# A change to a kernel

A Trainium2 kernel in Tile for eight cores. Each change is traced through the code before it is run; then its result is given, and at the end why.

## The inputs

From the reference program:

~~~python
D_MODEL = 1024
BATCH = 1
SEQ = 512
DEPTH = 1
PLE_DIM = 256
ROPE_THETA = 500000.0
EPS = 1e-6
NEG_INF = -1e30
MIX_WIDTH = D_MODEL
MLA_V_DIM = 64
MLA_NOPE_DIM = 64
MLA_ROPE_DIM = 32
MLA_QK_DIM = MLA_NOPE_DIM + MLA_ROPE_DIM
MLA_WIDTH = MIX_WIDTH // 2
MLA_HEADS = MLA_WIDTH // MLA_V_DIM
MLA_Q_RANK = 3 * D_MODEL // 8
MLA_KV_RANK = 4 * MLA_V_DIM
Q_BLOCK = 128
DIL_HEAD_DIM = 64
DIL_WIDTH = MIX_WIDTH - MLA_WIDTH
DIL_HEADS = DIL_WIDTH // DIL_HEAD_DIM
DIL_ROT_DIM = DIL_HEAD_DIM // 4
DIL_PATTERNS = ((128, 1), (512, 4), (2048, 16))
IN_SPLITS = (MLA_Q_RANK, MLA_KV_RANK, MLA_ROPE_DIM, DIL_WIDTH, DIL_WIDTH, DIL_WIDTH)
IN_WIDTH = sum(IN_SPLITS)
PEER_KEYS = 128
PEER_EXPERTS = PEER_KEYS * PEER_KEYS
PEER_HEADS = 8
PEER_QDIM = 128
PEER_HALF = PEER_QDIM // 2
PEER_TOPK = 16
PEER_CHUNK = 128
kernel_name = "hybrid_mla_dilswa_peer_encoder"
_first_inputs = setup_float32
_narrow_inputs = setup_float32
~~~

The reference program's inputs, by name, type and shape, before any split over the cores:

~~~text
x: bfloat16 [1, 512, 1024]
p: bfloat16 [1, 1, 512, 256]
g_mix: bfloat16 [1, 1024]
w_in: bfloat16 [1, 1024, 2208]
g_cq: bfloat16 [1, 384]
w_uq: bfloat16 [1, 384, 768]
g_ckv: bfloat16 [1, 256]
w_ukv: bfloat16 [1, 256, 1024]
g_out_mla: bfloat16 [1, 512]
g_out_dil: bfloat16 [1, 512]
w_out: bfloat16 [1, 1024, 1024]
g_ffn: bfloat16 [1, 1024]
w_peer_q: bfloat16 [1, 1024, 1024]
peer_keys1: bfloat16 [1, 128, 64]
peer_keys2: bfloat16 [1, 128, 64]
peer_u: bfloat16 [1, 16384, 1024]
peer_v: bfloat16 [1, 16384, 1024]
g_ple: bfloat16 [1, 1024]
w_ple_gate: bfloat16 [1, 1024, 1024]
w_ple_proj: bfloat16 [1, 256, 1024]
g_final: bfloat16 [1024]
~~~

## The kernel

This version passes the check below. Parts that the changes do not touch are left out, as marked.

~~~python
import numpy as np
import ml_dtypes
import concourse.bass as bass
from concourse import mybir
BF = mybir.dt.bfloat16
HF = mybir.dt.float16
F32 = mybir.dt.float32
I32 = mybir.dt.int32
ACT = mybir.ActivationFunctionType
ALU = mybir.AluOpType
AX = mybir.AxisListType
EPS = 1e-6
ALL = ("core_a", "core_b", "hbm")
GROUPS = [list(range(8))]
NEG = -30000.0
def input_shard_spec():
    return {
# ... lines 18 to 23 stand in the diff
    }
def _mult(d):
    d = np.abs(d)
    c = (d <= 64).astype(np.float32)
    c += ((d % 4 == 0) & (d <= 256)).astype(np.float32)
    c += (d % 16 == 0).astype(np.float32)
    return c
def _rope_t(seq, rot):
    inv = 500000.0 ** (-np.arange(0, rot, 2, dtype=np.float32) / rot)
    ang = (np.arange(seq, dtype=np.float32)[:, None] * inv[None, :].astype(np.float32)).T
    c, s = np.cos(ang), np.sin(ang)
    return np.concatenate([c, c], 0), np.concatenate([-s, s], 0)
def kernel(tc, ins, outs):
    nc = tc.nc
    out = outs[0]
    bf = ml_dtypes.bfloat16
    pidx = np.arange(128)
    def pack(parts):
        cols, offs, o = [], {}, 0
        for nm, a in parts:
            a = np.ascontiguousarray(a).view(np.uint16).reshape(128, -1)
            cols.append(a)
# ... lines 46 to 52 stand in the diff
    cm, sm = _rope_t(512, 32)
    cd, sd = _rope_t(512, 16)
    qs = 96.0 ** -0.5
# ... lines 56 to 79 stand in the diff
    ropeo_d = nc.inline_tensor(ropeo.astype(np.float32), name="c_ro")
    x, w_in, out_t = ins["x"], ins["w_in"], out
    order = {mybir.EngineType.PE, mybir.EngineType.Activation, mybir.EngineType.DVE}
    with (tc.sbuf_pool(name="cst", bufs=1) as cp, tc.psum_pool(name="psum", bufs=1) as pp,
          tc.manual_schedule(engines=order)):
        nc.scalar.preload_act_table_set("natural_log_exp_and_others")
        SYNC = mybir.DependencyInfo(mybir.DependencyClass.Sync, mybir.DependencyReason.SCHED_ONLY)
        def ps(shape, dt, tag, name):
# ... lines 88 to 94 stand in the diff
        gcol = cp.tile([128, 37], F32, name="gcol")
        hT = cp.tile([128, 8, 64], F32, name="hT")
        xnT = cp.tile([128, 8, 64], HF, name="xnT")
        pproj = cp.tile([128, 8, 64], F32, name="pproj")
        halves = cp.tile([128, 128], BF, name="halves")
        ones = cp.tile([128, 128], BF, name="ones")
        iotaM = cp.tile([128, 128, 16], BF, name="iotaM")
        iotai = cp.tile([128, 128], I32, name="iotai")
        iotar = cp.tile([128, 16], BF, name="iotar")
        epst = cp.tile([128, 4], F32, name="epst")
        one = cp.tile([128, 1], F32, name="one")
# ... lines 106 to 109 left out
        def a_(nm, dt=BF):
            o0, o1 = offa[nm]
            return cat[:, o0:o1].bitcast(dt) if dt != BF else cat[:, o0:o1]
        def c_(nm, dt=BF):
            o0, o1 = offc[nm]
            return cct[:, o0:o1].bitcast(dt) if dt != BF else cct[:, o0:o1]
# ... lines 116 to 122 left out
        def gb(cols, t):
            return cols.unsqueeze(2).broadcast_to([128, cols.shape[-1], t])
        with tc.sbuf_pool(name="front", bufs=1) as fp:
# ... lines 126 to 131 left out
            wcl = [nc.sync.dma_start(
# ... lines 133 to 143 left out
            G_FFN, G_PLE, G_FIN, G_CQ, G_CKV, G_OUT = 0, 8, 16, 24, 27, 29
            bg = []
            def bload(o, i):
                d = nc.sync.dma_start(out=o, in_=i)
                if len(bg) >= 4:
                    tc.add_manual_dep(d.ins, bg[-4].ins.name, SYNC, reason="few loads in flight")
                bg.append(d)
            def gload(o, nm, p):
                nc.sync.dma_start(out=o, in_=(ins[nm][0, :] if nm != "g_final" else ins[nm][:]).rearrange(
# ... lines 153 to 156 left out
            cbt = fp.tile([128, nb], BF, name="cbt")
            dcs = fp.tile([128, 2, 512], HF, name="dcs")
            rms = fp.tile([96, 2, 512], HF, name="rms")
            nc.gpsimd.memset(dcs[0:64, 0, :], 0.125)
            nc.gpsimd.memset(dcs[64:128, 0, :], 1.0)
            nc.gpsimd.memset(dcs[:, 1, :], 0.0)
# ... lines 163 to 170 stand in the diff
            gload(grow[24:32, 0:64], "g_out_mla", 64)
            gload(grow[24:32, 64:128], "g_out_dil", 64)
            gload(grow[0:8, :], "g_ffn", 128)
            gload(grow[8:16, :], "g_ple", 128)
            gload(grow[16:24, :], "g_final", 128)
            wout = fp.tile([128, 8, 1024], BF, name="wout")
            uns = []
            pu, pv = ins["peer_u"], ins["peer_v"]
            def load_u(e):
                un = cp.tile([128, 1024], BF, tag="un", bufs=6, name=f"un{e}")
                bload(un[:], pu[0, 128 * e:128 * e + 128, :])
                uns.append(un)
            for e in range(6):
                load_u(e)
            for hf in range(2):
                for r4 in range(2):
                    b0 = 512 * hf + 256 * r4
                    bload(wout[64 * hf:64 * hf + 64, 4 * r4:4 * r4 + 4, :],
                          ins["w_out"][0, b0:b0 + 256, :].rearrange("(r p) f -> p r f", p=64))
            kk = cp.tile([128, 128], BF, name="kk")
# ... lines 191 to 199 stand in the diff
                o0, o1 = offb[nm]
                return cbt[:, o0:o1].bitcast(dt) if dt != BF else cbt[:, o0:o1]
            identh, ident = a_("identh", HF), a_("ident")
            nc.vector.memset(ones[:], 1.0)
            nc.vector.memset(halves[:], 0.0)
            nc.vector.memset(halves[0:64, 0:64], 1.0)
# ... lines 206 to 208 left out
            def warm(n):
                w = ps([128, 512], F32, "u", f"warm{len(warmed)}")
                warmed.append(w)
# ... lines 212 to 214 left out
            csend = fp.tile([128, 6, 64], HF, name="csend")
            nc.vector.memset(csend[:, 5, :], 0.0)
            vd = fp.tile([128, 4, 128], HF, name="vd")
            nc.vector.memset(vd[:, :, 0:64], 1.0)
            vm = fp.tile([128, 4, 128], HF, name="vm")
# ... lines 220 to 223 left out
            tp = ps([128, 8, 64], BF, "tr", "tp_xo")
# ... lines 225 to 230 left out
            xg = fp.tile([128, 8, 64], F32, tag="xg", bufs=2, name="xg0")
# ... lines 232 to 237 left out
            for d in wcl[2:]:
                tc.add_manual_dep(d.ins, xodone.ins.name, SYNC, reason="behind the broadcast of x")
            X0 = cp.tile([128, 8, 8, 64], HF, name="X0", tag="XT")
            with tc.collective(replica_groups=GROUPS, shared_outs=[X0[:]], sems=1, stream="x") as cc:
                inc = cc.remote_dma_broadcast_einops(
                    X0[:], xoT[:], remote_sem=cc.sems[0], repeat="R p k f -> S p k R f")
                cc.wait_inc(cc.sems[0], inc, acquire=[X0[:]])
# ... lines 245 to 250 left out
            t1 = b_("t1")
            tbneg = fp.tile([128, 896], BF, name="tbneg")
            nc.vector.tensor_scalar(tbneg[:], t1, 0.0, NEG, ALU.is_equal, ALU.mult)
            osend = fp.tile([128, 512], HF, name="osend")
            class Head:
                pass
            def head(masked, nm):
                hd = Head()
                hd.masked, hd.nm = masked, nm
                hd.PT = fp.tile([128, 4, 4, 128], HF, name="PT" + nm)
                hd.P = {}
                return hd
            def score(hd, i):
                S = ps([128, 512], F32, "mm", f"S{hd.nm}{i}")
                nc.tensor.matmul(S[:], lhsT=hd.q[:, 128 * i:128 * i + 128], rhs=hd.k[:, :], start=True,
                                 stop=not hd.masked)
                if hd.masked:
                    nc.tensor.matmul(S[:], lhsT=ident, rhs=tbneg[:, 128 * (3 - i):128 * (3 - i) + 512],
                                     start=False, stop=True)
                m = fp.tile([128, 1], F32, tag="m", name=f"m{hd.nm}{i}", bufs=4)
                nc.vector.tensor_reduce(m[:], S[:], AX.X, ALU.max, negate=True)
                P = fp.tile([128, 512], HF, tag="P", name=f"P{hd.nm}{i}", bufs=4)
                nc.scalar.activation(P[:], S[:], ACT.Exp, bias=m[:])
                hd.P[i] = P
            def turn(hd, i):
                pt = ps([128, 4, 128], HF, "tr", f"pt{hd.nm}{i}")
                for kt in range(4):
                    nc.tensor.transpose(pt[:, 3 - kt, :], hd.P[i][:, 128 * kt:128 * kt + 128], identh)
                if hd.masked:
                    nc.vector.tensor_tensor(
                        hd.PT[:, :, i, :], pt[:],
# ... lines 282 to 296 stand in the diff
                    nc.tensor.transpose(tpu[:, k, :], uns[e][:, 128 * k:128 * k + 128], ident)
                if act:
                    nc.scalar.copy(uT[:, e, :, :], tpu[:])
                else:
                    nc.vector.tensor_scalar(uT[:, e, :, :].bitcast(I32), tpu[:].bitcast(I32), 0, None, ALU.bitwise_or)
            D, M = head(True, "d"), head(False, "m")
            D.v, M.v = vd, vm
            qkp = ps([128, 512], F32, "mm", "qkp")
# ... lines 305 to 307 left out
            qks = fp.tile([128, 512], HF, name="qks")
            nc.scalar.copy(qks[:], qkp[:])
            vps = ps([128, 4, 64], F32, "mm", "vdps")
            def vproj(i):
                for k in range(8):
                    nc.tensor.matmul(vps[:, i, :], lhsT=X0[:, k, 2 * i:2 * i + 2, :].rearrange("p a b -> p (a b)"),
# ... lines 314 to 320 stand in the diff
            nc.vector.tensor_tensor(rb[:], qkr[:], dcs[:, 1, :], ALU.mult)
            D.q = fp.tile([64, 512], HF, name="qdT")
            D.k = fp.tile([64, 512], HF, name="kdT")
            nc.vector.tensor_tensor(D.k[:], ra[64:128, :], rb[64:128, :], ALU.add)
            nc.vector.tensor_tensor(D.q[:], ra[0:64, :], rb[0:64, :], ALU.add)
            for i in range(1, 4):
                vproj(i)
            nc.scalar.copy(vd[:, :, 64:128], vps[:])
            ct = ps([128, 6, 64], F32, "mm", "ct")
            for c in (5, 0, 1, 2, 3, 4):
                for k in range(8):
                    if c < 5:
                        nc.tensor.matmul(ct[:, c, :], lhsT=wc[:, k, 128 * c:128 * c + 128], rhs=xoT[:, k, :],
                                         start=(k == 0), stop=(k == 7))
# ... lines 335 to 350 stand in the diff
            stat_r(rc[:, 1, :], [(ones[:], sqc[:, k, :]) for k in range(3, 5)], 256, ssc[:, 1, :], "k")
            nc.vector.tensor_tensor(csend[:, 0:3, :], cg[:, 0:3, :], bc(rc[:, 0, :], 3), ALU.mult)
            nc.vector.tensor_tensor(csend[:, 3:5, :], cg[:, 3:5, :], bc(rc[:, 1, :], 2), ALU.mult)
            krp = ps([96, 64], F32, "tr", "krp")
            pmh = b_("pm", HF)
            nc.tensor.matmul(krp[:], lhsT=pmh[64:96, :], rhs=krs[64:96, :], start=True, stop=True)
            kra = fp.tile([96, 128], F32, name="kra")
            nc.vector.tensor_tensor(kra[64:96, 0:64], krs[64:96, :], ropeo_t[64:96, 0:64], ALU.mult)
            nc.vector.tensor_tensor(kra[64:96, 64:128], krp[64:96, :], ropeo_t[64:96, 64:128], ALU.mult)
            nc.vector.tensor_tensor(csend[64:96, 5, :], kra[64:96, 0:64], kra[64:96, 64:128], ALU.add)
            C = fp.tile([128, 6, 8, 64], HF, name="C")
            with tc.collective(replica_groups=GROUPS, shared_outs=[C[:]], sems=1, stream="c") as cc:
# ... lines 363 to 428 stand in the diff
                    orecv[:], osend[:].rearrange("p (s f) -> p s f", s=8), remote_sem=cc.sems[0],
                    rearrange="R p S f -> S p R f")
                cc.wait_inc(cc.sems[0], inc, acquire=[orecv[:]])
            gps2 = ps([128, 32], BF, "u", "gpsb")
# ... lines 433 to 442 stand in the diff
            nc.vector.tensor_tensor(og[:], orecv[:], gb(gcol[:, G_OUT:G_OUT + 8], 64), ALU.mult)
            ro = fp.tile([128, 64], F32, name="ro")
            sso = ps([128, 64], F32, "tr", "sso")
            stat_r(ro[:], [(halves[:], sqo[:, k, :]) for k in range(8)], 512, sso[:], "o")
            mx = fp.tile([128, 8, 64], HF, name="mx")
            nc.vector.tensor_tensor(mx[:], og[:], bc(ro[:], 8), ALU.mult)
            sqh = fp.tile([128, 8, 64], BF, tag="sq", bufs=2, name="sqh")
            hg = fp.tile([128, 8, 64], F32, tag="xg", bufs=2, name="hg")
            ssh = ps([128, 64], F32, "tr", "ssh")
            for n in range(2):
                ch = slice(4 * n, 4 * n + 4)
                hp = ps([128, 4, 64], F32, "mm", f"hp{n}")
# ... lines 455 to 459 left out
                nc.vector.tensor_tensor(hT[:, ch, :], hp[:], xraw[:, ch, :], ALU.add)
                nc.scalar.activation(sqh[:, ch, :], hT[:, ch, :], ACT.Square)
                nc.vector.tensor_tensor(hg[:, ch, :], hT[:, ch, :], gb(gcol[:, G_FFN + 4 * n:G_FFN + 4 * n + 4], 64),
                                        ALU.mult)
            rh = fp.tile([128, 64], F32, name="rh")
            stat_r(rh[:], [(ones[:], sqh[:, k, :]) for k in range(8)], 1024, ssh[:], "h")
            xndone = nc.vector.tensor_tensor(xnT[:], hg[:], bc(rh[:], 8), ALU.mult)
            first_late = len(bg)
            po = cp.tile([64, 256], BF, name="po")
            bload(po[:], ins["p"][0, 0, :, :])
            wpr = cp.tile([128, 2, 1024], BF, name="wpr")
# ... lines 471 to 488 stand in the diff
                ap = ps([128, 512], F32, "mm", f"ap{e}")
                for k in range(8):
                    nc.tensor.matmul(ap[:], lhsT=uT[:, e, k, :], rhs=XT[:, :, k, :], start=(k == 0), stop=(k == 7))
                nc.scalar.activation(A[:, e, :, :, :].rearrange("p j r t -> p r j t"),
                                     ap[:].rearrange("p (r j t) -> p r j t", r=8, j=4), ACT.Gelu)
            Grs, oh = {}, {}
            def onehot(j):
                o1 = qp.tile([128, 128, 16], BF, tag="o1", name=f"o1_{j}", bufs=2)
                o2 = qp.tile([128, 128, 16], BF, tag="o2", name=f"o2_{j}", bufs=2)
                def pb(s):
                    return pix[:, s, 16 * j:16 * j + 16].unsqueeze(1).broadcast_to([128, 128, 16])
                nc.vector.tensor_tensor(o2[:], iotaM[:], pb(1), ALU.is_equal)
                nc.vector.tensor_tensor(o1[:], iotaM[:], pb(0), ALU.is_equal)
                nc.vector.tensor_tensor(o1[:], o1[:], pb(2), ALU.mult)
                oh[j] = (o1, o2)
            def gates(j):
                o1, o2 = oh[j]
                Gs = qp.tile([128, 128, 16], BF, tag="Gs", name=f"Gs{j}", bufs=2)
                for t4 in range(4):
                    gp = ps([128, 4, 128], F32, ("tr", "u")[t4 % 2], f"gp{j}{t4}")
                    for t in range(4):
                        nc.tensor.matmul(gp[:, t, :], lhsT=o2[:, :, 4 * t4 + t], rhs=o1[:, :, 4 * t4 + t],
                                         start=True, stop=True)
                    nc.scalar.copy(Gs[:, :, 4 * t4:4 * t4 + 4].rearrange("p i t -> p t i"), gp[:])
                Gr = qp.tile([128, 8, 16, 16], BF, name=f"Gr{j}")
                with tc.collective(replica_groups=GROUPS, shared_outs=[Gr[:]], sems=1, stream=f"g{j % 2}") as cc:
                    inc = cc.remote_dma_broadcast_einops(
                        Gr[:].rearrange("p r i t -> p r (i t)"), Gs[:].rearrange("p (s i) t -> p s (i t)", s=8),
                        remote_sem=cc.sems[0], rearrange="R p S f -> S p R f")
                    cc.wait_inc(cc.sems[0], inc, acquire=[Gr[:]])
                Grs[j] = Gr
            def weigh(j):
                for e2 in range(2):
                    es = slice(8 * e2, 8 * e2 + 8)
                    nc.vector.tensor_tensor(A[:, es, j, :, :], A[:, es, j, :, :],
                                            Grs[j][:, :, es, :].rearrange("p r e t -> p e r t"), ALU.mult)
            yrs = {}
            ybs = {}
            def second(j, n):
# ... lines 528 to 530 left out
                yp = ps([128, 512], F32, "mm", f"yp{j}{n}")
# ... lines 532 to 539 left out
                with tc.collective(replica_groups=GROUPS, shared_outs=[yr[:]], sems=1, stream=f"y{j % 2}") as cc:
                    inc = cc.remote_dma_broadcast_einops(
                        yr[:], yb[:], remote_sem=cc.sems[0], rearrange="R (S a) f -> S (R a) f")
                    cc.wait_inc(cc.sems[0], inc, acquire=[yr[:]])
                yrs[j] = yr
            sqy = qp.tile([128, 8, 64], BF, name="sqy")
            hgy = qp.tile([128, 8, 64], F32, name="hgy", tag="hgy")
            ry = qp.tile([128, 64], F32, name="ry")
            xpT = qp.tile([128, 8, 64], BF, name="xpT")
            def collect(j):
                js = slice(16 * j, 16 * j + 16)
                yr = yrs[j]
                yt = ps([128, 8, 16], F32, "u", f"yt{j}")
                for c in range(8):
                    nc.tensor.matmul(yt[:, c, :], lhsT=yr[:, 128 * c:128 * c + 128], rhs=c_("sel"), start=True, stop=True)
                nc.vector.tensor_tensor(hT[:, :, js], yt[:], hT[:, :, js], ALU.add)
                nc.vector.tensor_tensor(sqy[:, :, js], hT[:, :, js], hT[:, :, js], ALU.mult)
                nc.vector.tensor_tensor(hgy[:, :, js], hT[:, :, js], gb(gcol[:, G_PLE:G_PLE + 8], 16), ALU.mult)
            def finish_(j):
                js = slice(16 * j, 16 * j + 16)
# ... lines 560 to 602 stand in the diff
                    src = senc[:, b, 128 * s:128 * s + 128]
                    t2 = qp.tile([128, 128], F32, tag="t2", name=f"t2_{b}{s}", bufs=2)
                    nc.vector.max(out=vv[:, b, s, 0:8], in_=src)
                    nc.vector.match_replace(out=t2[:], in_to_replace=vv[:, b, s, 0:8], in_values=src, imm_value=-3e38)
                    nc.vector.max(out=vv[:, b, s, 8:16], in_=t2[:])
            idi = qp.tile([128, 2, 4, 16], I32, name="idi")
            idb = qp.tile([128, 2, 4, 16], BF, name="idb")
# ... lines 610 to 612 left out
            cand = qp.tile([128, 4, NCAND], F32, name="cand")
            o = 0
            for a, n1, n2 in blocks:
                nc.vector.tensor_tensor(
                    cand[:, :, o:o + n1 * n2].rearrange("p b (r c) -> p b r c", r=n1),
                    vv[:, :, 0, a:a + n1].unsqueeze(3).broadcast_to([128, 4, n1, n2]),
                    vv[:, :, 1, 0:n2].unsqueeze(2).broadcast_to([128, 4, n1, n2]), ALU.add)
                o += n1 * n2
            nc.vector.scalar_tensor_tensor(
                cand[:].bitcast(I32), cand[:].bitcast(I32), -256,
                c_("code", I32).unsqueeze(1).broadcast_to([128, 4, NCAND]), ALU.bitwise_and, ALU.bitwise_or)
            tops = qp.tile([128, 4, 16], F32, name="tops")
            for b in range(4):
                t3 = qp.tile([128, NCAND], F32, tag="t3", name=f"t3_{b}", bufs=2)
# ... lines 627 to 629 left out
            ge = qp.tile([128, 4, 16], F32, name="ge")
            nc.vector.tensor_tensor(ge[:], tops[:], tops[:, :, 0:1].broadcast_to([128, 4, 16]), ALU.subtract)
            rki = qp.tile([128, 2, 64], I32, name="rki")
            rkb = qp.tile([128, 2, 64], BF, name="rkb")
            topf = tops[:].bitcast(I32).rearrange("p b k -> p (b k)")
# ... lines 635 to 641 stand in the diff
            for s in range(2):
                e4 = eq[:, 64 * s:64 * s + 64, :].rearrange("p (b k) r -> p b k r", b=4)
                nc.vector.tensor_tensor(
                    e4, e4, idb[:, s, :, :].unsqueeze(2).broadcast_to([128, 4, 16, 16]), ALU.mult)
            val = qp.tile([128, 3, 64], BF, name="val")
            for w in (8, 4, 2):
                nc.vector.tensor_tensor(eq[:, :, 0:w], eq[:, :, 0:w], eq[:, :, w:2 * w], ALU.add)
            nc.vector.tensor_tensor(val[:, 0:2, :].rearrange("p s k -> p (s k)"), eq[:, :, 0], eq[:, :, 1], ALU.add)
            nc.scalar.activation(ge[:], ge[:], ACT.Exp)
            gs = qp.tile([128, 4], F32, name="gs")
            nc.vector.tensor_reduce(gs[:], ge[:], AX.X, ALU.add)
            nc.vector.reciprocal(gs[:], gs[:])
# ... lines 654 to 705 stand in the diff
            sqf = qp.tile([128, 8, 64], BF, name="sqf")
            hgf = qp.tile([128, 8, 64], F32, name="hgf", tag="hgy")
            for n in range(2):
                ch = slice(4 * n, 4 * n + 4)
                gp2 = ps([128, 4, 64], F32, "mm", f"gate{n}")
                for c in range(4):
                    d0 = 128 * (4 * n + c)
                    for k in range(8):
                        nc.tensor.matmul(gp2[:, c, :], lhsT=wpl[:, k, d0:d0 + 128], rhs=xpT[:, k, :],
                                         start=(k == 0), stop=(k == 7))
                nc.vector.tensor_scalar(gt[:, ch, :], gp2[:], -43.0, None, ALU.max)
                nc.scalar.activation(gt[:, ch, :], gt[:, ch, :], ACT.Exp, scale=-1.0)
                nc.scalar.activation(gt[:, ch, :], gt[:, ch, :], ACT.Ln, bias=one[:])
                nc.scalar.activation(gt[:, ch, :], gt[:, ch, :], ACT.Exp, scale=-1.0)
                nc.vector.tensor_tensor(gt[:, ch, :], pproj[:, ch, :], gt[:, ch, :], ALU.mult)
                nc.vector.tensor_tensor(hT[:, ch, :], hT[:, ch, :], gt[:, ch, :], ALU.add)
                nc.scalar.activation(sqf[:, ch, :], hT[:, ch, :], ACT.Square)
# ... lines 723 to 728 left out
            for n in range(2):
# ... lines 730 to 732 left out
                tpo = ps([64, 512], BF, "tr", f"tpo{n}")
                for c in range(4):
                    nc.tensor.transpose(tpo[:, 128 * c:128 * c + 128], ob[:, c, :], ident)
                of = qp.tile([64, 512], BF, name=f"of{n}")
                nc.scalar.copy(of[:], tpo[:])
                ofull = ofs[:, n, :, :]
                with tc.collective(replica_groups=GROUPS, shared_outs=[ofull], sems=1, stream=f"y{n}") as cc:
                    inc = cc.remote_dma_broadcast_einops(
                        ofull, of[:], remote_sem=cc.sems[0], repeat="R p f -> S p R f")
                    cc.wait_inc(cc.sems[0], inc, acquire=[ofull])
                nc.sync.dma_start(out=out_t[0, :, 512 * n:512 * n + 512].rearrange("(r p) f -> p r f", p=64),
                                  in_=ofull)
~~~

## The check

Each version is built for the chip and then run in the instruction-level simulator with its race detector on. The run must end, and the outputs must be finite and agree with the reference within bounds. A version can fail by a data race, a semaphore race, a deadlock, NaN or inf, wrong values, a read of memory that it has not written, or a refusal by the build. The simulator fills memory that was never written with NaN and refuses most reads of bytes that still belong to an earlier tile. Tile gives a tile its slot at its first write; tiles of one tag take their slots in the order in which the code first writes them, while other ready work may be reordered; a deadlock over slots is found when the kernel is built.

## Change 1, to the kernel above

~~~diff
--- before.py
+++ after.py
@@ -18,6 +18,7 @@
         "x": (None, ALL, None),
         "w_uq": (None, None, ALL),
         "w_ukv": (None, None, ALL),
+        "w_peer_q": (None, None, ALL),
         "peer_u": (None, ALL, None),
         "peer_v": (None, ALL, None),
         "p": (None, None, ALL, None),
@@ -46,7 +47,14 @@
             offs[nm] = (o, o + a.shape[1])
             o += a.shape[1]
         return np.concatenate(cols, 1).view(bf), offs, o
-    ca, offa, na = pack([("identh", np.eye(128, dtype=np.float16)), ("ident", np.eye(128, dtype=bf))])
+    pm = np.zeros((128, 96), np.float16)
+    pd = np.zeros((128, 128), np.float16)
+    for j in range(32):
+        pm[64 + (j + 16) % 32, 64 + j] = 1
+    for b0 in (0, 64):
+        for j in range(16):
+            pd[b0 + (j + 8) % 16, b0 + j] = 1
+    ca, offa, na = pack([("identh", np.eye(128, dtype=np.float16)), ("ident", np.eye(128, dtype=bf)), ("pd", pd)])
     ca_d = nc.inline_tensor(ca, name="c_a")
     dd = np.arange(7)
     tb = _mult(128 * (dd[None, :, None] - 3) + pidx[None, None, :] - pidx[:, None, None])
@@ -56,24 +64,15 @@
     rm_d = nc.inline_tensor(np.concatenate([cm * qs, sm * qs], 1).astype(np.float16), name="c_rm")
     rd = np.concatenate([cd, sd], 1)
     rd_d = nc.inline_tensor(np.stack([rd * 0.125, rd]).astype(np.float16), name="c_rd")
-    pm = np.zeros((128, 96), np.float16)
-    pd = np.zeros((128, 128), np.float16)
-    for j in range(32):
-        pm[64 + (j + 16) % 32, 64 + j] = 1
-    for b0 in (0, 64):
-        for j in range(16):
-            pd[b0 + (j + 8) % 16, b0 + j] = 1
     cb, offb, nb = pack([
-        ("pd", pd), ("pm", pm), ("t1", tb.astype(bf))])
+        ("pm", pm), ("t1", tb.astype(bf))])
     cb_d = nc.inline_tensor(cb, name="c_b")
-    i2 = (pidx[:, None] % 64 == np.arange(64)[None, :]).astype(bf)
-    hmask = np.repeat((pidx[:, None] // 64 == np.arange(2)[None, :]).astype(np.float32)[:, :, None], 64, 2).astype(bf)
     blocks = [(0, 1, 16), (1, 1, 8), (2, 2, 5), (4, 4, 3), (8, 8, 1)]
     code = np.concatenate(
         [((a + np.arange(n1))[:, None] * 16 + np.arange(n2)[None, :]).ravel() for a, n1, n2 in blocks])
     NCAND = code.size
     sel = (pidx[:, None] % 16 == np.arange(16)[None, :]).astype(bf)
-    cc_, offc, ncol = pack([("i2", i2), ("hmask", hmask), ("code", np.tile(code.astype(np.int32), (128, 1))),
+    cc_, offc, ncol = pack([("code", np.tile(code.astype(np.int32), (128, 1))),
                             ("sel", sel)])
     cc_d = nc.inline_tensor(cc_, name="c_c")
     ropeo = np.stack([np.concatenate([cm[:, 64 * c:64 * c + 64], sm[:, 64 * c:64 * c + 64]], 1) for c in range(8)])
@@ -88,7 +87,8 @@
             return pp.tile(shape, dt, tag=tag, bufs={"mm": 4, "tr": 2, "u": 2}[tag], name=name)
         uT = cp.tile([128, 16, 8, 128], BF, name="uT")
         vsb = cp.tile([128, 16, 1024], BF, name="vsb")
-        wq = cp.tile([128, 8, 1024], BF, name="wq", tag="wq")
+        wq = cp.tile([128, 8, 128], BF, name="wq")
+        wpl = cp.tile([128, 8, 1024], BF, name="wpl")
         cat = cp.tile([128, na], BF, name="cat")
         cct = cp.tile([128, ncol], BF, name="cct")
         gmix = cp.tile([128, 8], F32, name="gmix")
@@ -163,8 +163,13 @@
             nc.sync.dma_start(out=dcs[0:16, :, :].rearrange("p a c -> p (a c)"), in_=rd_d[0, :, :])
             nc.sync.dma_start(out=dcs[64:80, :, :].rearrange("p a c -> p (a c)"), in_=rd_d[1, :, :])
             bload(cbt[:], cb_d[:, :])
+            wcl.append(bg[-1])
             wuq = fp.tile([128, 3, 96], BF, name="wuq")
             bload(wuq[:], ins["w_uq"][0, :, :].rearrange("(k p) c -> p k c", p=128))
+            wur = fp.tile([128, 3, 96], BF, name="wur")
+            nc.gpsimd.memset(wur[:, :, 0:64], 0.0)
+            nc.gpsimd.tensor_copy(wur[:, :, 64:80], wuq[:, :, 80:96])
+            nc.gpsimd.tensor_copy(wur[:, :, 80:96], wuq[:, :, 64:80])
             wukv = fp.tile([128, 2, 128], BF, name="wukv")
             bload(wukv[:], ins["w_ukv"][0, :, :].rearrange("(k p) c -> p k c", p=128))
             nc.sync.dma_start(out=rms[64:96, :, :].rearrange("p a c -> p (a c)"), in_=rm_d[:, :])
@@ -191,9 +196,7 @@
             bload(kk[:, 0:64], ins["peer_keys1"][0, :, :])
             bload(kk[:, 64:128], ins["peer_keys2"][0, :, :])
             bload(cct[:], cc_d[:, :])
-            for q in range(4):
-                bload(wq[:, 2 * q:2 * q + 2, :],
-                      ins["w_peer_q"][0, 256 * q:256 * q + 256, :].rearrange("(k p) c -> p k c", p=128))
+            bload(wq[:], ins["w_peer_q"][0, :, :].rearrange("(k p) c -> p k c", p=128))
             for e in range(6, 16):
                 load_u(e)
             def b_(nm, dt=BF):
@@ -282,15 +285,18 @@
                         t1[:, 128 * i:128 * i + 512].rearrange("p (a b) -> p a b", a=4), ALU.mult)
                 else:
                     nc.vector.tensor_copy(hd.PT[:, :, i, :], pt[:])
-            def pv_(hd, osl, dsl):
-                O = ps([128, 512], F32, "mm", "O" + hd.nm)
+            def gather(hd):
+                hd.O = ps([128, 512], F32, "mm", "O" + hd.nm)
                 for kt in range(4):
-                    nc.tensor.matmul(O[:], lhsT=hd.v[:, kt, :], rhs=hd.PT[:, 3 - kt, :, :].rearrange("p a b -> p (a b)"),
+                    nc.tensor.matmul(hd.O[:], lhsT=hd.v[:, kt, :],
+                                     rhs=hd.PT[:, 3 - kt, :, :].rearrange("p a b -> p (a b)"),
                                      start=(kt == 0), stop=(kt == 3))
-                rec = fp.tile([128, 512], F32, tag="rec", name="rec" + hd.nm, bufs=1)
-                nc.scalar.activation(rec[osl, :], O[dsl, :], ACT.Ln)
-                nc.scalar.activation(rec[osl, :], rec[osl, :], ACT.Exp, scale=-1.0)
-                nc.vector.tensor_tensor(osend[osl, :], O[osl, :], rec[osl, :], ALU.mult)
+            def denom(hd, osl, dsl):
+                hd.rec = fp.tile([128, 512], F32, name="rec" + hd.nm, tag="r" + hd.nm)
+                nc.scalar.activation(hd.rec[osl, :], hd.O[dsl, :], ACT.Ln)
+                nc.scalar.activation(hd.rec[osl, :], hd.rec[osl, :], ACT.Exp, scale=-1.0)
+            def settle(hd, osl):
+                nc.vector.tensor_tensor(osend[osl, :], hd.O[osl, :], hd.rec[osl, :], ALU.mult)
             def turn_u(e, act=False):
                 tpu = ps([128, 8, 128], BF, "u", f"tpu{e}")
                 for k in range(8):
@@ -314,7 +320,7 @@
                                      rhs=wd[:, k, 128:192], start=(k == 0), stop=(k == 7))
             vproj(0)
             qkr = ps([128, 512], F32, "mm", "qkr")
-            nc.tensor.matmul(qkr[:], lhsT=b_("pd", HF), rhs=qks[:], start=True, stop=True)
+            nc.tensor.matmul(qkr[:], lhsT=a_("pd", HF), rhs=qks[:], start=True, stop=True)
             ra = fp.tile([128, 512], HF, tag="ra", name="ra_d")
             rb = fp.tile([128, 512], HF, tag="rb", name="rb_d")
             nc.vector.tensor_tensor(ra[:], qks[:], dcs[:, 0, :], ALU.mult)
@@ -335,16 +341,47 @@
                     else:
                         nc.tensor.matmul(ct[0:96, c, :], lhsT=wc[:, k, 576:672], rhs=xoT[:, k, :],
                                          start=(k == 0), stop=(k == 7))
+            def mla_qk():
+                qmp = ps([96, 512], F32, "mm", "qmp")
+                qmr = ps([96, 512], F32, "mm", "qmr")
+                for w, o in ((wuq, qmp), (wur, qmr)):
+                    for k in range(3):
+                        nc.tensor.matmul(o[:], lhsT=w[:, k, :], rhs=C[:, k, :, :].rearrange("p a b -> p (a b)"),
+                                         start=(k == 0), stop=(k == 2))
+                M.q = fp.tile([96, 512], HF, name="qmT")
+                M.k = fp.tile([96, 512], HF, name="kmT")
+                nc.scalar.mul(M.q[0:64, :], qmp[0:64, :], 96.0 ** -0.5)
+                ram = fp.tile([128, 512], F32, name="ra_m", tag="rm")
+                rbm = fp.tile([128, 512], F32, name="rb_m", tag="rd")
+                nc.vector.tensor_tensor(ram[64:96, :], qmp[64:96, :], rms[64:96, 0, :], ALU.mult)
+                nc.vector.tensor_tensor(rbm[64:96, :], qmr[64:96, :], rms[64:96, 1, :], ALU.mult)
+                kps = ps([64, 512], F32, "mm", "kps")
+                for k in range(2):
+                    nc.tensor.matmul(kps[:], lhsT=wukv[:, k, 0:64],
+                                     rhs=C[:, 3 + k, :, :].rearrange("p a b -> p (a b)"), start=(k == 0), stop=(k == 1))
+                nc.gpsimd.tensor_copy(M.k[64:96, :].rearrange("p (a b) -> p a b", a=8), C[64:96, 5, :, :])
+                nc.scalar.copy(M.k[0:64, :], kps[:])
+                nc.vector.tensor_tensor(M.q[64:96, :], ram[64:96, :], rbm[64:96, :], ALU.add)
+            def mla_v():
+                vpm = ps([128, 4, 64], F32, "mm", "vmps")
+                for i in range(4):
+                    for k in range(2):
+                        nc.tensor.matmul(vpm[:, i, :],
+                                         lhsT=C[:, 3 + k, 2 * i:2 * i + 2, :].rearrange("p a b -> p (a b)"),
+                                         rhs=wukv[:, k, 64:128], start=(k == 0), stop=(k == 1))
+                nc.scalar.copy(vm[:, :, 0:64], vpm[:])
+            sqc = fp.tile([128, 5, 64], BF, name="sqc")
+            nc.scalar.activation(sqc[:], ct[:, 0:5, :], ACT.Square)
+            krs = fp.tile([96, 64], HF, name="krs")
+            nc.scalar.copy(krs[64:96, :], ct[64:96, 5, :])
+            cg = fp.tile([128, 8, 64], F32, tag="xg", bufs=2, name="cg")
+            nc.vector.tensor_tensor(cg[:, 0:5, :], ct[:, 0:5, :], gb(gcol[:, G_CQ:G_CQ + 5], 64), ALU.mult)
+            lo, hi = slice(0, 64), slice(64, 128)
+            score(D, 0)
             gpc = ps([128, 37], BF, "u", "gpsc")
             nc.tensor.transpose(gpc[:, 0:5], growc[:], ident[0:5, 0:5])
             for o0, o1, n in ((24, 27, 384), (27, 29, 256)):
                 nc.vector.tensor_scalar(gcol[:, o0:o1], gpc[:, o0 - 24:o1 - 24], float(n) ** 0.5, None, ALU.mult)
-            sqc = fp.tile([128, 5, 64], BF, name="sqc")
-            nc.scalar.activation(sqc[:], ct[:, 0:5, :], ACT.Square)
-            krs = fp.tile([96, 64], HF, name="krs")
-            nc.scalar.copy(krs[64:96, :], ct[64:96, 5, :])
-            cg = fp.tile([128, 5, 64], F32, name="cg")
-            nc.vector.tensor_tensor(cg[:], ct[:, 0:5, :], gb(gcol[:, G_CQ:G_CQ + 5], 64), ALU.mult)
             rc = fp.tile([128, 2, 64], F32, name="rc")
             ssc = ps([128, 2, 64], F32, "u", "ssc")
             stat_r(rc[:, 0, :], [(ones[:], sqc[:, k, :]) for k in range(3)], 384, ssc[:, 0, :], "q")
@@ -363,66 +400,33 @@
                 inc = cc.remote_dma_broadcast_einops(
                     C[:], csend[:], remote_sem=cc.sems[0], repeat="R p k f -> S p k R f")
                 cc.wait_inc(cc.sems[0], inc, acquire=[C[:]])
-            def mla_q():
-                qmp = ps([96, 512], F32, "mm", "qmp")
-                for k in range(3):
-                    nc.tensor.matmul(qmp[:], lhsT=wuq[:, k, :], rhs=C[:, k, :, :].rearrange("p a b -> p (a b)"),
-                                     start=(k == 0), stop=(k == 2))
-                qms = fp.tile([96, 512], HF, name="qms")
-                nc.scalar.copy(qms[:], qmp[:])
-                return qms
-            def mla_k():
-                kps = ps([64, 512], F32, "mm", "kps")
-                for k in range(2):
-                    nc.tensor.matmul(kps[:], lhsT=wukv[:, k, 0:64],
-                                     rhs=C[:, 3 + k, :, :].rearrange("p a b -> p (a b)"), start=(k == 0), stop=(k == 1))
-                M.k = fp.tile([96, 512], HF, name="kmT")
-                nc.vector.tensor_copy(M.k[64:96, :].rearrange("p (a b) -> p a b", a=8), C[64:96, 5, :, :])
-                nc.scalar.copy(M.k[0:64, :], kps[:])
-            def mla_rope(qms):
-                qmr = ps([96, 512], F32, "mm", "qmr")
-                nc.tensor.matmul(qmr[:], lhsT=pmh[64:96, :], rhs=qms[64:96, :], start=True, stop=True)
-                ram = fp.tile([128, 512], F32, tag="rec", name="ra_m", bufs=1)
-                rbm = fp.tile([96, 512], F32, name="rb_m")
-                M.q = fp.tile([96, 512], HF, name="qmT")
-                nc.vector.tensor_tensor(ram[64:96, :], qms[64:96, :], rms[64:96, 0, :], ALU.mult)
-                nc.vector.tensor_scalar(M.q[0:64, :], qms[0:64, :], 96.0 ** -0.5, None, ALU.mult)
-                nc.vector.tensor_tensor(rbm[64:96, :], qmr[64:96, :], rms[64:96, 1, :], ALU.mult)
-                nc.vector.tensor_tensor(M.q[64:96, :], ram[64:96, :], rbm[64:96, :], ALU.add)
-            def mla_v():
-                vpm = ps([128, 4, 64], F32, "mm", "vmps")
-                for i in range(4):
-                    for k in range(2):
-                        nc.tensor.matmul(vpm[:, i, :],
-                                         lhsT=C[:, 3 + k, 2 * i:2 * i + 2, :].rearrange("p a b -> p (a b)"),
-                                         rhs=wukv[:, k, 64:128], start=(k == 0), stop=(k == 1))
-                nc.scalar.copy(vm[:, :, 0:64], vpm[:])
-            for i in range(3):
-                score(D, i)
+            score(D, 1)
+            score(D, 2)
             turn(D, 0)
             score(D, 3)
+            turn_u(0, True)
             turn(D, 1)
-            turn_u(0, True)
-            qms = mla_q()
+            turn_u(1, True)
             turn(D, 2)
-            mla_k()
-            mla_rope(qms)
+            mla_qk()
             turn(D, 3)
             mla_v()
+            turn_u(2)
             score(M, 0)
             score(M, 1)
-            pv_(D, slice(64, 128), slice(0, 64))
             score(M, 2)
+            gather(D)
             turn(M, 0)
-            turn_u(1)
             score(M, 3)
             turn(M, 1)
-            turn_u(2)
+            denom(D, hi, lo)
+            turn_u(3)
             turn(M, 2)
-            turn_u(3)
+            settle(D, hi)
             turn(M, 3)
-            turn_u(4, True)
-            pv_(M, slice(0, 64), slice(64, 128))
+            gather(M)
+            denom(M, lo, hi)
+            settle(M, lo)
             orecv = fp.tile([128, 8, 64], HF, name="orecv")
             with tc.collective(replica_groups=GROUPS, shared_outs=[orecv[:]], sems=1, stream="o") as cc:
                 inc = cc.remote_dma_broadcast_einops(
@@ -433,10 +437,16 @@
             nc.tensor.transpose(gps2[:], grow[:], ident[0:32, 0:32])
             for o0, o1, p0, n in ((0, 24, 0, 1024), (29, 37, 24, 512)):
                 nc.vector.tensor_scalar(gcol[:, o0:o1], gps2[:, p0:p0 + o1 - o0], float(n) ** 0.5, None, ALU.mult)
-            turn_u(5)
-            turn_u(6, True)
+            turn_u(4)
+            turn_u(5, True)
+            turn_u(6)
             turn_u(7)
-            turn_u(8, True)
+            kblk = cp.tile([128, 256], BF, name="kblk")
+            nc.vector.memset(kblk[:], 0.0)
+            tpkk = ps([128, 128], BF, "u", "tpkk")
+            nc.tensor.transpose(tpkk[:], kk[:], ident)
+            nc.vector.tensor_copy(kblk[0:64, 0:128], tpkk[0:64, :])
+            nc.vector.tensor_copy(kblk[64:128, 128:256], tpkk[64:128, :])
             sqo = fp.tile([128, 8, 64], BF, tag="sq", bufs=2, name="sqo")
             nc.vector.tensor_tensor(sqo[:], orecv[:], orecv[:], ALU.mult)
             og = fp.tile([128, 8, 64], F32, tag="xg", bufs=2, name="og")
@@ -471,18 +481,16 @@
             bload(wpr[:], ins["w_ple_proj"][0, :, :].rearrange("(k p) c -> p k c", p=128))
             for e in range(0, 16, 2):
                 bload(vsb[:, e:e + 2, :], pv[0, 128 * e:128 * e + 256, :].rearrange("(e p) d -> p e d", p=128))
-            tc.add_manual_dep(bg[first_late].ins, xndone.ins.name, SYNC, reason="behind the broadcast of h")
+            for q in range(4):
+                bload(wpl[:, 2 * q:2 * q + 2, :],
+                      ins["w_ple_gate"][0, 256 * q:256 * q + 256, :].rearrange("(k p) c -> p k c", p=128))
+            for d in bg[first_late:]:
+                tc.add_manual_dep(d.ins, xndone.ins.name, SYNC, reason="behind the broadcast of h")
             XT = cp.tile([128, 8, 8, 64], HF, name="XT", tag="XT")
             with tc.collective(replica_groups=GROUPS, shared_outs=[XT[:]], sems=1, stream="x") as cc:
                 inc = cc.remote_dma_broadcast_einops(
                     XT[:], xnT[:], remote_sem=cc.sems[0], repeat="R p k f -> S p R k f")
                 cc.wait_inc(cc.sems[0], inc, acquire=[XT[:]])
-            kblk = cp.tile([128, 256], BF, name="kblk")
-            nc.gpsimd.memset(kblk[:], 0.0)
-            tpkk = ps([128, 128], BF, "u", "tpkk")
-            nc.tensor.transpose(tpkk[:], kk[:], ident)
-            nc.vector.tensor_copy(kblk[0:64, 0:128], tpkk[0:64, :])
-            nc.vector.tensor_copy(kblk[64:128, 128:256], tpkk[64:128, :])
         with tc.sbuf_pool(name="peer", bufs=1, reuse_waits="tile") as qp:
             A = qp.tile([128, 16, 4, 8, 16], BF, name="A", tag="A")
             def first(e):
@@ -560,43 +568,28 @@
                 ssy = ps([128, 16], F32, "u", f"ssy{j}")
                 stat_r(ry[:, js], [(ones[:], sqy[:, k, js]) for k in range(8)], 1024, ssy[:], f"y{j}")
                 nc.vector.tensor_tensor(xpT[:, :, js], hgy[:, :, js], bc(ry[:, js], 8), ALU.mult)
-            qps = ps([128, 8, 64], F32, "tr", "qps")
-            for hh in range(8):
-                for k in range(8):
-                    nc.tensor.matmul(qps[:, hh, :], lhsT=wq[:, k, 128 * hh:128 * hh + 128], rhs=xnT[:, k, :],
-                                     start=(k == 0), stop=(k == 7))
-            qsb = qp.tile([128, 8, 64], HF, name="qsb")
+            nc.scalar.preload_act_table_set("gelu_and_others")
+            for e in range(8, 16):
+                turn_u(e, e % 3 == 1)
+            qps = ps([128, 512], F32, "mm", "qps")
+            for k in range(8):
+                nc.tensor.matmul(qps[:], lhsT=wq[:, k, :], rhs=XT[:, :, k, :], start=(k == 0), stop=(k == 7))
+            qsb = qp.tile([128, 512], HF, name="qsb")
             nc.vector.tensor_copy(qsb[:], qps[:])
+            first(0)
             senc = qp.tile([128, 4, 256], F32, name="senc")
             for b2 in range(2):
                 sps = ps([128, 2, 256], F32, "tr", f"sps{b2}")
                 for bb in range(2):
                     b = 2 * b2 + bb
-                    nc.tensor.matmul(sps[:, bb, :],
-                                     lhsT=qsb[:, 2 * b:2 * b + 2, :].rearrange("p a t -> p (a t)"),
-                                     rhs=kblk[:], start=True, stop=True)
+                    nc.tensor.matmul(sps[:, bb, :], lhsT=qsb[:, 128 * b:128 * b + 128], rhs=kblk[:],
+                                     start=True, stop=True)
                 nc.vector.scalar_tensor_tensor(
                     senc[:, 2 * b2:2 * b2 + 2, :].bitcast(I32).rearrange("p b (s k) -> p (b s) k", s=2),
                     sps[:].bitcast(I32).rearrange("p b (s k) -> p (b s) k", s=2), -128,
                     iotai[:].unsqueeze(1).broadcast_to([128, 4, 128]), ALU.bitwise_and, ALU.bitwise_or)
-            wpl = cp.tile([128, 8, 1024], BF, name="wpl", tag="wq")
-            for q in range(4):
-                bload(wpl[:, 2 * q:2 * q + 2, :],
-                      ins["w_ple_gate"][0, 256 * q:256 * q + 256, :].rearrange("(k p) c -> p k c", p=128))
-            turn_u(9, True)
-            first(0)
-            turn_u(10, True)
-            first(1)
-            turn_u(11, True)
-            first(2)
-            turn_u(12, True)
-            first(3)
-            turn_u(13, True)
-            first(4)
-            turn_u(14, True)
-            first(5)
-            turn_u(15, True)
-            first(6)
+            for e in range(1, 7):
+                first(e)
             vv = qp.tile([128, 4, 2, 16], F32, name="vv")
             for b in range(4):
                 for s in range(2):
@@ -635,7 +628,7 @@
             nc.vector.tensor_scalar(rki[:, 0, :], topf, 4, 15, ALU.arith_shift_right, ALU.bitwise_and)
             nc.vector.tensor_scalar(rki[:, 1, :], topf, 15, None, ALU.bitwise_and)
             nc.vector.tensor_copy(rkb[:], rki[:])
-            eq = qp.tile([128, 128, 16], BF, name="eq")
+            eq = qp.tile([128, 128, 16], BF, name="eq", tag="Gs", bufs=2)
             nc.vector.tensor_tensor(
                 eq[:], rkb[:].rearrange("p s k -> p (s k)").unsqueeze(2).broadcast_to([128, 128, 16]),
                 iotar[:].unsqueeze(1).broadcast_to([128, 128, 16]), ALU.is_equal)
@@ -654,52 +647,59 @@
             nc.vector.tensor_tensor(val[:, 2, :].rearrange("p (b k) -> p b k", b=4), ge[:],
                                     gs[:].unsqueeze(2).broadcast_to([128, 4, 16]), ALU.mult)
             first(7)
-            lt = qp.tile([128, 3, 2, 64], BF, name="lt")
-            for s in range(3):
-                nc.vector.tensor_tensor(lt[:, s, :, :], val[:, s, :].unsqueeze(1).broadcast_to([128, 2, 64]),
-                                        c_("hmask").rearrange("p (a b) -> p a b", a=2), ALU.mult)
-            pps = ps([128, 3, 64], F32, "tr", "pps")
-            for s in range(3):
-                nc.tensor.matmul(pps[:, s, :], lhsT=lt[:, s, :, :].rearrange("p a b -> p (a b)"), rhs=c_("i2"),
-                                 start=True, stop=True)
+            vt = [ps([16, 2 - q, 512], BF, ("tr", "u")[q], f"vt{q}") for q in range(2)]
+            for b in range(4):
+                for q in range(3):
+                    nc.tensor.transpose(vt[q // 2][:, q % 2, 128 * b:128 * b + 128], val[:, q, 16 * b:16 * b + 16], ident)
+            vsend = qp.tile([16, 8, 3, 64], BF, name="vsend")
+            for q in range(2):
+                nc.vector.tensor_copy(vsend[:, :, 2 * q:2 * q + 2 - q, :].rearrange("p r s t -> p s r t"),
+                                      vt[q][:].rearrange("p s (r t) -> p s r t", r=8))
             pix = qp.tile([128, 3, 64], BF, name="pix")
-            nc.vector.tensor_copy(pix[:], pps[:])
+            with tc.collective(replica_groups=GROUPS, shared_outs=[pix[:]], sems=1, stream="o") as cc:
+                inc = cc.remote_dma_broadcast_einops(
+                    pix[:].rearrange("p s t -> p (s t)"), vsend[:].rearrange("p r s t -> p r (s t)"),
+                    remote_sem=cc.sems[0], rearrange="R k S f -> S (R k) f")
+                cc.wait_inc(cc.sems[0], inc, acquire=[pix[:]])
             first(8)
-            onehot(0)
-            onehot(1)
             first(9)
-            gates(0)
-            onehot(2)
-            first(10)
-            first(11)
-            gates(1)
-            onehot(3)
-            first(12)
             tp = ps([128, 2, 64], BF, "u", "tp_p")
             for k in range(2):
                 nc.tensor.transpose(tp[:, k, :], po[:, 128 * k:128 * k + 128], ident[0:64, 0:64])
             pT = cp.tile([128, 2, 64], BF, name="pT")
             nc.scalar.copy(pT[:], tp[:])
+            onehot(0)
+            onehot(1)
+            first(10)
             pj = ps([128, 8, 64], F32, "u", "pj")
             for c in range(8):
                 for k in range(2):
                     nc.tensor.matmul(pj[:, c, :], lhsT=wpr[:, k, 128 * c:128 * c + 128], rhs=pT[:, k, :],
                                      start=(k == 0), stop=(k == 1))
             nc.scalar.copy(pproj[:], pj[:])
+            gates(0)
+            onehot(2)
+            first(11)
+            first(12)
+            gates(1)
+            onehot(3)
             first(13)
+            first(14)
             gates(2)
-            first(14)
             first(15)
             gates(3)
             nc.scalar.preload_act_table_set("natural_log_exp_and_others")
+            weigh(0)
+            weigh(1)
             for j in range(4):
-                weigh(j)
                 second(j, 0)
                 if j:
                     collect(j - 1)
                 second(j, 1)
                 if j:
                     finish_(j - 1)
+                if j + 2 < 4:
+                    weigh(j + 2)
             collect(3)
             finish_(3)
             gt = qp.tile([128, 8, 64], F32, name="gt")
~~~

### Trace

1. The hunks, in order.
 - Spec: `w_peer_q` sharded on columns, 128 per core.
 - Constants: `pd` moves from `cbt` to `cat`; `i2` and `hmask` go.
 - Tiles: `wq` shrinks to [128,8,128]; `wpl` gets its own 16 KiB in `cp`.
 - Loads: the `cbt` load joins `wcl`; new `wur` is built by GpSimd from `wuq`; `wq` comes in one load.
 - Attention: `pv_` splits into `gather`/`denom`/`settle`, tags `rd`, `rm`; `qkr` takes `pd` from `a_`.
 - `mla_qk`/`mla_v` replace four helpers. `sqc`, `krs`, `cg` and `score(D, 0)` now stand before the `gpc` block; `cg` takes tag `xg`.
 - Schedule: scores, turns and `turn_u` reordered; `kblk` built earlier, memset on VectorE.
 - Late loads: `wpl` joins, and each late load waits for `xndone`.
 - Peer: query on 512 tokens of one head; `turn_u(8..15)`; `eq` on tag `Gs`; transposes, `vsend` and a second collective on stream "o" replace `lt`/`pps`; the `weigh` calls move.

2. Peer query shapes. `w_peer_q` is 1024 x 1024, so a core's shard is 1024 x 128, and `"(k p) c -> p k c"` gives [128,8,128]. `qps` takes `lhsT=wq[:, k, :]` (M=128) and `rhs=XT[:, :, k, :]` (8 x 64 = 512 columns), which is one bank of fp32. `sps` takes `qsb[:, 128 * b:128 * b + 128]`, so row p of batch b is token 128b+p. Each `sps` is 2 x 256 x 4 = 2048 bytes, one bank. Closed.

3. Does the exchange put the right values in `pix`? `val[:, q, 16*b:16*b+16]` is [128,16], and its transpose is [16,128] at columns 128b of `vt[q // 2][:, q % 2, ...]`. q=0 and q=1 land in `vt[0]` ([16,2,512] BF, 2048 bytes); q=2 lands in `vt[1][:, 0, ...]`. The copies fill `vsend` s 0:2 and then 2:3, so all three are written. `"R k S f -> S (R k) f"` places 16 rows from each of 8 senders on 128 partitions, with f = 3*64 = 192. Partition 16R+k is head R, rank k. The old order over partitions was different, but `gates` contracts over all 128, so order among them does not matter. Closed.

4. Stream "o" twice: can a fast core's `pix` traffic meet a slow core's wait for `orecv`? A core reaches `vsend` only through `XT`, which needs every core's `xnT`, and `xnT` is computed from that core's `orecv`. The first exchange is therefore finished everywhere, and `acquire=[pix[:]]` covers the reader.

5. Is `wur` the rotation? `pm[64 + (j + 16) % 32, 64 + j] = 1` gives output 64+j the input 64+(j+16)%32. `wur[:, :, 64:80]` takes columns 80:96 and `wur[:, :, 80:96]` takes 64:80: the same permutation, and columns 0:64 are memset. The operands are all in SBUF, so the Trainium skill's PSUM page (GpSimd cannot touch PSUM) is kept. The same holds for the GpSimd copy from `C` into `M.k`.

6. Is `cbt` behind `xodone` a cycle? `wcl[2:]` now includes it, and the fifth background load onward chains on it. The printed use of `x` before `X0` needs `cat` and `gmix`, not `cbt`. The lines between `warm` and `xodone` are partly left out; nothing printed makes `xodone` need a `b_` constant. `t1` is taken after `X0`.

7. Late loads. `po` chains to `un12`, whose slot needs `turn_u(6)`; that precedes `xndone`. The first `vsb` load chains to `un14`, whose slot needs `turn_u(8)`, now in the peer part. `turn_u(8)` needs `un8` (slot from `turn_u(2)`), `ident` and a "u" bank, none of which needs `vsb`. No cycle is found.

8. Space. `cp` changes by +2048 (`wq` plus `wpl` against the shared tag), +256 (`pd`), -384 (`i2`, `hmask`): +1920 bytes. `front`: +576 (`wur`), -1024 (`qms`), -1280 (`cg`): -1728. `peer`: -4096 (`eq`), -768 (`lt`), +3072 (`vsend`): -1792. Either peak grows by under 200 bytes; the total cannot be formed because tiles are left out.

9. The `ct` block has moved reads, so each operand needs its writer. After `ct` the new order is:
 `nc.scalar.activation(sqc[:], ct[:, 0:5, :], ACT.Square)`,
 `nc.scalar.copy(krs[64:96, :], ct[64:96, 5, :])`,
 `nc.vector.tensor_tensor(cg[:, 0:5, :], ct[:, 0:5, :], gb(gcol[:, G_CQ:G_CQ + 5], 64), ALU.mult)`,
 `score(D, 0)`,
 and only then `gpc`, its transpose and
 `nc.vector.tensor_scalar(gcol[:, o0:o1], gpc[:, o0 - 24:o1 - 24], ...)`.
 `G_CQ` is 24, so `cg` reads `gcol[:, 24:29]`. Who has written columns 24 to 28 by then?

10. The writers of `gcol` in print are two loops. The first covers (24,27) and (27,29), exactly the five columns, and now stands after the read. The second, after `orecv`, covers 0:24 and 29:37 and is later still. Before the change the first loop stood directly ahead of `cg`, because the removed `sqc`/`krs`/`cg` lines followed it.

11. Could scheduling rescue this? Dependencies come from the order in which code accesses the tile. The read of `gcol[:, 24:29]` comes first, so the later write is ordered after it as a write-after-read, not before. VectorE is also in the manual `order` set, so it keeps the written order: `cg`, then the score's `tensor_reduce`, then `gcol`. No schedule moves the write ahead.

12. Could an unseen line fill the columns? `gcol` is created by `cp.tile([128, 37], F32, name="gcol")` with no printed memset. Lines 106 to 109 and 206 to 250 are partly left out. The five columns already have their dedicated writer, which would make an earlier write of the same values redundant; even a constant fill would lose the `g_cq`/`g_ckv` gains. By the printed lines, these bytes are unwritten at the read, and no printed line has even given `gcol` its slot.

13. What follows from it: `cg[:, 0:5, :]` feeds `csend[:, 0:3, :]` and `csend[:, 3:5, :]`, broadcast into `C`, so NaN fill would reach every MLA query, key and value. The read itself comes earlier than any of that.

14. Remaining places, briefly. `rd` is first used by `rb_m` and later by `recd`; `rm` by `ra_m` and then `recm`. Both earlier tiles end at the `M.q[64:96]` add, ahead of `denom(D)`. `cg` is the second `xg` tile, and `og` follows `xg0`. In the "mm" tag `S` for D,0 to D,3 follow `qkp`, `vps`, `qkr` and `ct`, whose readers all stand earlier in code. `recd` on partitions 64:128 reads `O` on 0:64 through ScalarE, with one tensor input. `kblk` is written by its memset and two copies before `sps`.

15. Weighing. The only fault found is certain on every schedule: `cg` reads `gcol[:, 24:29]` before its only printed writer. It is met early, before the exchange of `C`. NaN on the way is its consequence, so the forecast is a read of memory never written, with NaN as the nearest alternative label.

Verdict before the run: it reads memory that it has not written, or goes out of bounds (chance of passing: 4 in 100).

### Result

The version read memory that it had not written, or went out of bounds.

~~~text
concourse.bass_interp.WorkerFailure: Worker process crashed during simulation: 1 (exit code 1), 2 (exit code 1), 3 (exit code 1), 4 (exit code 1), 5 (exit code 1), 6 (exit code 1), 7 (exit code 1), 8 (exit code 1)
Worker 1 raised RuntimeError: Attempt to read data for sbuf tensor gcol_110 (id: 13) accessed memory that's uninitialized
(The other workers' errors are in this exception's `raised`, and on stderr.)
~~~

## Trying a fix

Step 9 found this fault: the message's `gcol_110` is the tile `gcol`, whose columns 24:29 `cg` reads. The repair puts the `gpc` block ahead of `cg`; `score(D, 0)` stays before the statistics. The other printed `gcol` reads follow the second loop, so none shares the slip.

~~~diff
--- before.py
+++ after.py
@@ -375,12 +375,12 @@
             krs = fp.tile([96, 64], HF, name="krs")
             nc.scalar.copy(krs[64:96, :], ct[64:96, 5, :])
+            gpc = ps([128, 37], BF, "u", "gpsc")
+            nc.tensor.transpose(gpc[:, 0:5], growc[:], ident[0:5, 0:5])
+            for o0, o1, n in ((24, 27, 384), (27, 29, 256)):
+                nc.vector.tensor_scalar(gcol[:, o0:o1], gpc[:, o0 - 24:o1 - 24], float(n) ** 0.5, None, ALU.mult)
             cg = fp.tile([128, 8, 64], F32, tag="xg", bufs=2, name="cg")
             nc.vector.tensor_tensor(cg[:, 0:5, :], ct[:, 0:5, :], gb(gcol[:, G_CQ:G_CQ + 5], 64), ALU.mult)
             lo, hi = slice(0, 64), slice(64, 128)
             score(D, 0)
-            gpc = ps([128, 37], BF, "u", "gpsc")
-            nc.tensor.transpose(gpc[:, 0:5], growc[:], ident[0:5, 0:5])
-            for o0, o1, n in ((24, 27, 384), (27, 29, 256)):
-                nc.vector.tensor_scalar(gcol[:, o0:o1], gpc[:, o0 - 24:o1 - 24], float(n) ** 0.5, None, ALU.mult)
             rc = fp.tile([128, 2, 64], F32, name="rc")
             ssc = ps([128, 2, 64], F32, "u", "ssc")
~~~

Both ranges of the first loop, 24:27 and 27:29, are now written before `cg` reads them. No tile is added, and `gpc` still precedes `ssc` in tag "u". TensorE now waits for `growc` before `score(D, 0)`, and no printed load of it depends on that score. What remains is a second fault that the early stop hid, for instance in the second use of stream "o". Chance of passing: 82 in 100.

The patched version passed the check.

The run confirms that the moved block supplies the columns that `cg` reads, and that no fault hid behind the first in the simulator; no chip ran it. It cures the fault. It gives up `score(D, 0)` standing ahead of the `gpc` transpose and the `gcol` writes. Moving the two `cg` lines below the loop would be another repair that keeps this order. No run tested the other hunks alone.

## Why change 1 failed

Tile takes dependencies from the order in which the code accesses a tile: a write that stands later is held behind the read and cannot supply it. Before the change the loop stood ahead of `cg`, with the `sqc` and `krs` lines between.

A chip would likely be harmed too (not run): nothing shown here gives it such a check, so `cg` would take whatever bytes SBUF held, and `csend` would carry them into `C`.

The trace in hindsight. The forecast was right by the right cause: steps 9 to 11 decided it. Only step 10's "directly ahead of `cg`" is false, because the `sqc` and `krs` lines stood between; the argument needs only that the loop stood ahead.

Step 14 holds on the tags it checks: `rb_m` and `ra_m`, the earlier tiles of `rd` and `rm`, are last read at the `M.q[64:96]` add, ahead of `denom(D)`.

Step 8's `front` sum of "-1728" is false: it leaves out the 256 bytes by which `cbt` shrinks when `pd` leaves it. The sum is -1984, so with the +1920 of `cp` the `front` peak falls by 64 bytes, and only the `peer` peak grows, by 128. It also leaves out the `rec` tags, which change nothing: formerly one `rec` (2048) plus `rb_m` (2048); now `rd` and `rm`, also 4096.

Step 12 rested on left-out lines; the result settles that they do not fill all the bytes read. Step 6 also leaned on unseen lines; the patched version keeps that code and passes, which closes its doubt in the simulator. Its "the fifth background load onward chains on it" is too wide: `bload` ties each load to the one four before it, so by these edges only every fourth load after `cbt` hangs on it; the conclusion is not touched.

To carry over. When instructions are moved to earlier places in a kernel, look up for each moved read the line that writes those exact columns and check that it still stands above; Tile orders a later write behind the read and does not supply the data.
